# A change to a kernel

A Trainium2 kernel in Tile. Each change is traced through the code before it is run; then its result is given, and at the end why.

## The inputs

From the reference program:

~~~python
D_MODEL = 1024
BATCH = 1
SEQ = 1024
DEPTH = 1
MIX_WIDTH = D_MODEL
POOL_WIDTH = MIX_WIDTH // 2
POOL_WINDOWS = (2, 4, 8, 16)
N_POOL_GROUPS = len(POOL_WINDOWS)
POOL_GROUP_DIM = POOL_WIDTH // N_POOL_GROUPS
RET_WIDTH = MIX_WIDTH - POOL_WIDTH
RET_HEADS = 4
RET_HEAD_DIM = RET_WIDTH // RET_HEADS
RET_CHUNK = 128
ROPE_BASE = 10000.0
IN_WIDTH = POOL_WIDTH + 4 * RET_WIDTH
D_FF = 2816
EPS = 1e-6
kernel_name = "macaron_pool_retention_hybrid"
_drawn_inputs = setup_inputs
def setup_inputs(seed: int = 0) -> dict:
    key = jax.random.key(seed)
    ks = jax.random.split(key, 20)
    f32 = jnp.float32
    def nrm(k, shape, fan_in):
        return jax.random.normal(k, shape, f32) * (fan_in ** -0.5)
    def gain(k, shape):
        return 1.0 + 0.05 * jax.random.normal(k, shape, f32)
    L = DEPTH
    return {
        "x": jax.random.normal(ks[0], (BATCH, SEQ, D_MODEL), f32),
        "ffn1_norm": gain(ks[1], (L, D_MODEL)),
        "ffn1_w1": nrm(ks[2], (L, D_MODEL, D_FF), D_MODEL),
        "ffn1_w3": nrm(ks[3], (L, D_MODEL, D_FF), D_MODEL),
        "ffn1_w2": nrm(ks[4], (L, D_FF, D_MODEL), D_FF),
        "mix_norm": gain(ks[5], (L, D_MODEL)),
        "w_in": nrm(ks[6], (L, D_MODEL, IN_WIDTH), D_MODEL),
        "pool_w": nrm(ks[7], (L, N_POOL_GROUPS, POOL_GROUP_DIM, POOL_GROUP_DIM), POOL_GROUP_DIM),
        "pool_scale": gain(ks[8], (L, POOL_WIDTH)),
        "ret_norm": gain(ks[9], (L, RET_WIDTH)),
        "w_out": nrm(ks[10], (L, MIX_WIDTH, D_MODEL), MIX_WIDTH),
        "ffn2_norm": gain(ks[11], (L, D_MODEL)),
        "ffn2_w1": nrm(ks[12], (L, D_MODEL, D_FF), D_MODEL),
        "ffn2_w3": nrm(ks[13], (L, D_MODEL, D_FF), D_MODEL),
        "ffn2_w2": nrm(ks[14], (L, D_FF, D_MODEL), D_FF),
        "final_norm": gain(ks[15], (D_MODEL,)),
    }
def setup_inputs(seed=0):
    import zlib
    import numpy as np
    out = dict(_drawn_inputs(seed))
    spreads = {}
    factors = {'ret_norm': 3.411, 'ffn2_norm': 3.474}
    for name, (base, spread) in spreads.items():
        noise = np.random.default_rng([zlib.crc32(name.encode()), seed]).standard_normal(out[name].shape)
        drawn = base * np.exp(spread * noise) if base else spread * noise
        out[name] = __import__('jax').numpy.asarray(drawn.astype(out[name].dtype))
    for name, factor in factors.items():
        out[name] = (out[name] * factor).astype(out[name].dtype)
    return out
~~~

## The kernel

This version passes the check below.

~~~python
from contextlib import ExitStack
from itertools import chain
import concourse.bass as bass
import concourse.tile as tile
from concourse import mybir
from concourse._compat import with_exitstack
F32 = mybir.dt.float32
F32R = mybir.dt.float32r
AF = mybir.ActivationFunctionType
ALU = mybir.AluOpType
PSUM = bass.MemoryType.PSUM
DRAM = bass.MemoryType.DRAM
P = 128
T = 1024
D = 1024
FF = 2816
NK = D // P
NF = FF // P
HT = 512
EPS = 1e-6
HEADS = 4
WINDOWS = (2, 4, 8, 16)
CHUNKS = [list(range(a, b)) for a, b in ((0, 4), (4, 10), (10, 16), (16, 22))]
U = 512
PAD = 16
@with_exitstack
def block(ctx, tc, a):
    nc = tc.nc
    const = ctx.enter_context(tc.tile_pool(name="const", bufs=1))
    wp = ctx.enter_context(tc.tile_pool(name="wp", bufs=3))
    up = ctx.enter_context(tc.tile_pool(name="up", bufs=1))
    rp = ctx.enter_context(tc.tile_pool(name="rp", bufs=1))
    pp = ctx.enter_context(tc.tile_pool(name="pp", bufs=8, space=PSUM))
    dp = ctx.enter_context(tc.tile_pool(name="dp", bufs=1, space=DRAM))
    ones = const.tile([P, P], F32R, name="ones")
    raw = wp.tile([P, U], F32, name="raw", tag="raw")
    nc.vector.memset(raw[:, :P], 1.0)
    nc.scalar.copy(ones, raw[:, :P])
    cols = const.tile([P, 40], F32, name="cols")
    g_ffn1, g_mix, g_ffn2, g_fin = (cols[:, 8 * i:8 * i + 8] for i in range(4))
    g_ret, s_pool = cols[:, 32:36], cols[:, 36:40]
    invc = const.tile([P, 16], F32, name="invc")
    def ps(n=HT):
        t = pp.tile([P, HT], F32, name="ps", tag="ps")
        return t[:, :n]
    def split(src, hi, lo, lo_eng=None):
        nc.scalar.copy(hi, src)
        (lo_eng or nc.vector).tensor_tensor(out=lo, in0=src, in1=hi.bitcast(F32), op=ALU.subtract)
    early = {}
    def fetch(*key, into=None):
        if key not in early:
            raw = wp.tile([P, U], F32, name="raw", tag="raw")
            nc.sync.dma_start(out=raw, in_=a[key[0]][key[1:]])
            early[key] = into or tuple(wp.tile([P, U], F32R, name="w" + p, tag="w" + p) for p in "hl")
            split(raw, *early[key])
    def unit(*key, then=None):
        fetch(*key)
        if then:
            fetch(*then)
        return early.pop(key)
    def mm3(out, l, r, start, stop):
        (lh, ll), (rh, rl) = l, r
        nc.tensor.matmul(out, lh, rh, start=start, stop=False)
        nc.tensor.matmul(out, ll, rh, start=False, stop=False)
        nc.tensor.matmul(out, lh, rl, start=False, stop=stop)
    def cut(pair, *idx):
        return tuple(x[idx] for x in pair)
    def halves(n=2):
        return [slice(i * T // n, (i + 1) * T // n) for i in range(n)]
    HV = halves()
    class Norm:
        def __init__(self, tmp):
            self.tmp = tmp
            self.r = rp.tile([P, T], F32, name="r", tag="r")
        def add(self, x, sl, first):
            if first:
                nc.scalar.activation(self.r[:, sl], x, AF.Square)
                return
            sq = self.tmp.tile([P, HT], F32, name="sq", tag="t0", bufs=2)[:, :sl.stop - sl.start]
            nc.scalar.activation(sq, x, AF.Square)
            nc.vector.tensor_tensor(out=self.r[:, sl], in0=self.r[:, sl], in1=sq, op=ALU.add)
        def finish(self, sl, tmp=None):
            r = self.r[:, sl]
            s = (tmp or self.tmp).tile([P, HT], F32, name="rs", tag="t1", bufs=2)[:, :sl.stop - sl.start]
            for _ in rstd(r, D, r, s):
                pass
    def rstd(sq, n, r, s, eng=nc.vector):
        w = r.shape[-1]
        def t(tag, dt=F32):
            return rp.tile([P, HT], dt, name=tag, tag=tag)[:, :w]
        hi, lo = t("n0", F32R), t("n1", F32R)
        split(sq, hi, lo)
        yield
        o = ps(w)
        nc.tensor.matmul(o, ones, hi, start=True, stop=False)
        nc.tensor.matmul(o, ones, lo, start=False, stop=True)
        v = t("n2")
        nc.vector.tensor_scalar(out=v, in0=o, scalar1=1.0 / n, scalar2=EPS, op0=ALU.mult, op1=ALU.add)
        nc.scalar.activation(r, v, AF.Abs_reciprocal_sqrt)
        eng.tensor_tensor(out=s, in0=r, in1=r, op=ALU.mult)
        eng.tensor_tensor(out=s, in0=s, in1=v, op=ALU.mult)
        eng.tensor_scalar(out=s, in0=s, scalar1=-0.5, scalar2=1.5, op0=ALU.mult, op1=ALU.add)
        eng.tensor_tensor(out=r, in0=r, in1=s, op=ALU.mult)
    def u_tile(k, pool=up):
        return tuple(pool.tile([P, T], F32R, name=f"u{p}{k}", tag=f"u{p}{k}") for p in "hl")
    def scale_split(x, gain, hi, lo):
        nc.scalar.activation(hi, x, AF.Copy, scale=gain)
        nc.vector.scalar_tensor_tensor(
            out=lo, in0=x, scalar=gain, in1=hi.bitcast(F32), op0=ALU.mult, op1=ALU.subtract
        )
    def ffn(pool, x, u, r, w13, w2, norm, done, feed=None, after=None, last=False):
        keys, at, per = [], 0, U // P
        for fbs in CHUNKS:
            keys += [(w13, fb, w, kk) for fb in fbs for kk in range(2) for w in range(2)]
            keys += [(w2, at + i) for i in range(NK * len(fbs) // per)]
            at += NK * len(fbs) // per
        follow = dict(zip(keys, keys[1:] + [after]))
        def weights(*key):
            return unit(*key, then=follow[key])
        if feed:
            fetch(*keys[0])
            feed(0)
            follow[keys[0]] = None
        at = 0
        for ci, fbs in enumerate(CHUNKS):
            final = last and ci == len(CHUNKS) - 1
            g = {}
            for i, fb in enumerate(fbs):
                if last and i < 4:
                    g[fb] = u_tile(i)
                else:
                    g[fb] = tuple(pool.tile([P, T], F32R, name=f"g{p}{i}", tag=f"g{p}{i}") for p in "hl")
                acc = [[ps() for _ in HV] for _ in range(2)]
                for kk in range(2):
                    for w in range(2):
                        wu = weights(w13, fb, w, kk)
                        for k in range(4):
                            kb = 4 * kk + k
                            if feed and ci == i == w == 0 and kb < NK - 1:
                                feed(kb + 1)
                            st = cut(wu, slice(None), slice(k * P, k * P + P))
                            for h, sl in enumerate(HV):
                                mm3(acc[w][h], st, cut(u[kb], slice(None), sl), kb == 0, kb == NK - 1)
                    if norm:
                        norm.pop(0)()
                for h, sl in enumerate(HV):
                    s = pool.tile([P, HT], F32, name="s", tag="t0", bufs=2)
                    b = pool.tile([P, HT], F32, name="b", tag="t1", bufs=2)
                    nc.vector.tensor_tensor(out=s, in0=acc[0][h], in1=r[:, sl], op=ALU.mult)
                    nc.scalar.activation(s, s, AF.Silu)
                    nc.vector.tensor_tensor(out=b, in0=acc[1][h], in1=r[:, sl], op=ALU.mult)
                    nc.gpsimd.tensor_tensor(out=b, in0=s, in1=b, op=ALU.mult)
                    split(b, *cut(g[fb], slice(None), sl))
            tiles = [(d, fb) for d in range(NK) for fb in fbs]
            kept = {}
            def down(i):
                if i in kept:
                    return kept[i]
                if not final:
                    return weights(w2, at + i)
                if i < 3:
                    return unit(w2, at + i, then=(w2, at + i + 1) if i < 2 else None)
                if i % 2:
                    kept["u"] = u_tile(*[(4,), (5,), (6,), (7,), (0, ux)][(i - 3) // 2])
                fetch(w2, at + i, into=cut(kept["u"], slice(None), slice((i - 3) % 2 * U, (i - 3) % 2 * U + U)))
                kept[i] = unit(w2, at + i)
                return kept[i]
            runs = [[HV[0]], [slice(512, 768)], [slice(768, 1024)]] if final else [HV]
            for ri, sls in enumerate(runs):
                for i, (d, fb) in enumerate(tiles):
                    if i % per == 0:
                        wu = down(i // per)
                    if fb == fbs[0]:
                        acc = [ps(sl.stop - sl.start) for sl in sls]
                    st = cut(wu, slice(None), slice(i % per * P, i % per * P + P))
                    for o, sl in zip(acc, sls):
                        mm3(o, st, cut(g[fb], slice(None), sl), fb == fbs[0], fb == fbs[-1])
                    if fb != fbs[-1]:
                        continue
                    for o, sl in zip(acc, sls):
                        nc.vector.scalar_tensor_tensor(
                            out=x[d][:, sl], in0=o, scalar=0.5, in1=x[d][:, sl], op0=ALU.mult, op1=ALU.add
                        )
                        if ci == len(CHUNKS) - 1:
                            done(d, sl)
                    if final and (ri > 0 and d == 3 or d == NK - 1 and ri == len(runs) - 1):
                        done(None, runs[ri - 1 if d == 3 else ri][0])
            at += NK * len(fbs) // per
    h_dram = dp.tile([NK, P, T], F32, name="h_dram", tag="h_dram")
    f1 = tc.tile_pool(name="f1", bufs=1, reuse_waits="tile")
    pool = f1.__enter__()
    x = [pool.tile([P, T], F32, name=f"x{k}", tag=f"x{k}") for k in range(NK)]
    u = [u_tile(k) for k in range(NK)]
    n1 = Norm(pool)
    nc.scalar.dma_start(out=cols, in_=a["cols"])
    nc.scalar.dma_start(out=invc, in_=a["invc"])
    nc.sync.dma_start(out=x[0][:, HV[0]], in_=a["x"][0, :, HV[0]])
    def feed1(k):
        if k == 0:
            nc.sync.dma_start(out=x[0][:, HV[1]], in_=a["x"][0, :, HV[1]])
        for n in range(1, 3) if k == 0 else (2 * k + 1, 2 * k + 2):
            if n < NK:
                nc.sync.dma_start(out=x[n], in_=a["x"][n])
        for sl in HV:
            scale_split(x[k][:, sl], g_ffn1[:, k:k + 1], u[k][0][:, sl], u[k][1][:, sl])
    def norm1():
        for k in range(NK):
            for sl in HV:
                n1.add(x[k][:, sl], sl, k == 0)
        n1.finish(HV[0])
    um = []
    nm = [None]
    def done1(d, sl):
        if not um:
            um.extend(u_tile(k) for k in range(NK))
            nm[0] = Norm(pool)
        nc.gpsimd.dma_start(out=h_dram[d, :, sl], in_=x[d][:, sl])
        scale_split(x[d][:, sl], g_mix[:, d:d + 1], um[d][0][:, sl], um[d][1][:, sl])
        nm[0].add(x[d][:, sl], sl, d == 0)
    ffn(pool, x, u, n1.r, "f1_w13", "f1_w2", [norm1, lambda: n1.finish(HV[1])], done1, feed1, ("w_t", 3, 0))
    f1.__exit__(None, None, None)
    u, r = um, nm[0].r
    cr = tc.tile_pool(name="cr", bufs=1, reuse_waits="tile", side="right")
    cpool = cr.__enter__()
    ma = tc.tile_pool(name="ma", bufs=1, reuse_waits="tile")
    pool = ma.__enter__()
    cat = [None] * 8
    cosr = pool.tile([P, T], F32, name="cosr")
    sinr = pool.tile([P, T], F32, name="sinr")
    rcol = const.tile([P, NK], F32, name="rcol")
    r_dram = dp.tile([1, T], F32, name="r_dram", tag="r_dram")
    blks = [("w_t", b, kk) for b in (3, 2, 1, 0, 4, 8, 12, 5, 9, 13, 6, 10, 14, 7, 11, 15) for kk in range(2)]
    follow = dict(zip(blks, blks[1:] + [("w_o", 0, 1)]))
    follow["w_t", 12, 1] = ("w_v", 0, 0)
    follow["w_t", 14, 1] = ("w_v", 1, 0)
    def proj(blk, evac, late=None):
        acc = [ps() for _ in HV]
        for kk in range(2):
            wu = unit("w_t", blk, kk, then=follow["w_t", blk, kk])
            for k in range(4):
                kb = 4 * kk + k
                st = cut(wu, slice(None), slice(k * P, k * P + P))
                for h, sl in enumerate(HV):
                    mm3(acc[h], st, cut(u[kb], slice(None), sl), kb == 0, kb == NK - 1)
                if kb == 3 and late:
                    late()
                if kb < NK - 1:
                    yield
        for h, sl in enumerate(HV):
            evac(sl, acc[h])
        yield
    def run(gen, n=None):
        while n is None or n > 0:
            if next(gen, run) is run:
                return
            n = None if n is None else n - 1
    def proj_v(pair):
        vh = pool.tile([P, NK, 256], F32R, name="vh", tag="vh")
        vl = pool.tile([P, NK, 256], F32R, name="vl", tag="vl")
        for t0 in (0, 4):
            acc = [ps(256) for _ in range(4)]
            for q in range(4):
                last = ("w_t", 5 + 2 * pair, 0) if t0 else ("w_v", pair, 0)
                wu = unit("w_v", pair, q, then=("w_v", pair, q + 1) if q < 3 else last)
                for kb in (2 * q, 2 * q + 1):
                    rhs = cut(wu, slice(None), slice(kb % 2 * 256, kb % 2 * 256 + 256))
                    for i, o in enumerate(acc):
                        tb = t0 + i
                        mm3(o, cut(u[kb], slice(None), slice(tb * P, tb * P + P)), rhs, kb == 0, kb == NK - 1)
            for i, o in enumerate(acc):
                tb = t0 + i
                scale_split(o, rcol[:, tb:tb + 1], vh[:, tb], vl[:, tb])
        return vh, vl
    def rope(name):
        n = 2 if name == "q" else 1
        w, bufs = (HT, 3) if name == "q" else (T, 2)
        out = [
            tuple(pool.tile([P, w], F32R, name=name + p, tag=name + p, bufs=bufs) for p in "hl") for _ in range(n)
        ]
        todo = []
        def evac(sl, o):
            e = pool.tile([P, HT], F32, name="e", tag="e", bufs=2)
            f = pool.tile([P, HT], F32, name="f", tag="t1", bufs=2)
            nc.vector.tensor_tensor(out=e, in0=o, in1=cosr[:, sl], op=ALU.mult)
            nc.scalar.copy(f[0:64], o[64:128])
            nc.scalar.copy(f[64:128], o[0:64])
            nc.gpsimd.tensor_tensor(out=f, in0=f, in1=sinr[:, sl], op=ALU.mult)
            nc.gpsimd.tensor_tensor(out=e, in0=e, in1=f, op=ALU.add)
            todo.append((e, cut(out[0], slice(None), sl) if n == 1 else out[sl.start // HT]))
        def late():
            for e, pair in todo:
                split(e, *pair)
        return out, evac, late
    def gate():
        sg = pool.tile([P, T], F32, name="sg", tag="sg", bufs=2)
        def evac(sl, o):
            nc.vector.tensor_tensor(out=sg[:, sl], in0=o, in1=r[:, sl], op=ALU.mult)
            nc.scalar.activation(sg[:, sl], sg[:, sl], AF.Silu)
        return sg, evac
    acc, parts, decs = {}, {}, {}
    def scores(hd, h, j):
        if hd not in decs:
            decs[hd] = pool.tile([P, T], F32, name="dec", tag="dec", bufs=1)
            nc.sync.dma_start(out=decs[hd], in_=a["decay"][hd])
        q, k = qs[hd][h], ks[hd][0]
        at = max(0, j * P - h * HT)
        n, off = HT - at, h * HT + at - j * P
        s = ps(n)
        mm3(s, cut(k, slice(None), slice(j * P, j * P + P)), cut(q, slice(None), slice(at, HT)), True, True)
        e = pool.tile([P, HT], F32, name="p", tag="t0", bufs=2)[:, :n]
        ph = pool.tile([P, HT], F32R, name="ph", tag="ph", bufs=2)[:, :n]
        pl = pool.tile([P, HT], F32R, name="pl", tag="pl", bufs=2)[:, :n]
        nc.vector.tensor_tensor(out=e, in0=s, in1=decs[hd][:, off:off + n], op=ALU.mult)
        split(e, ph, pl)
        parts[hd, h, j] = (ph, pl), at
    def values(hd, h, j):
        if j == 0:
            acc[hd, h] = ps()
        p, at = parts.pop((hd, h, j))
        vs = slice(hd % 2 * P, hd % 2 * P + P)
        mm3(acc[hd, h][:, at:], cut(vs_of[hd // 2], slice(None), j, vs), p, j == 0, j == 4 * h + 3)
    def close(hd, h):
        if h == 0:
            if hd == HEADS - 1:
                cat[4 + hd] = u_tile(7)
            else:
                cat[4 + hd] = tuple(cpool.tile([P, T], F32R, name=f"c{p}{hd}") for p in "hl")
        sl, o = HV[h], acc.pop((hd, h))
        eng = nc.vector if hd == HEADS - 1 and h else nc.gpsimd
        sq, y, ro = (pool.tile([P, HT], F32, name=n, tag=n, bufs=1) for n in ("sq", "y", "ro"))
        nc.scalar.activation(sq, o, AF.Square)
        nc.vector.scalar_tensor_tensor(
            out=y, in0=o, scalar=g_ret[:, hd:hd + 1], in1=sgs[hd][:, sl], op0=ALU.mult, op1=ALU.mult
        )
        yield from rstd(sq, P, ro, sq, eng)
        eng.tensor_tensor(out=y, in0=y, in1=ro, op=ALU.mult)
        yield
        split(y, *cut(cat[4 + hd], slice(None), sl))
    pool_dram = dp.tile([4, P, T], F32, name="pool_dram", tag="pool_dram")
    wpu = unit("pool_w")
    def pool_in(gi):
        w = WINDOWS[gi]
        t = pool.tile([P, PAD + T], F32, name="pu", tag="vh")
        nc.vector.memset(t[:, 0:PAD], 0.0)
        out = []
        def evac(sl, o):
            nc.vector.tensor_tensor(out=t[:, PAD + sl.start:PAD + sl.stop], in0=o, in1=r[:, sl], op=ALU.mult)
            if sl is not HV[-1]:
                return
            cur, step = t, 1
            for lv in range(gi + 1):
                nxt = pool.tile([P, PAD + T], F32, name="pw", tag=("vl", "dec")[lv % 2])
                lo = 2 << lv
                nc.vector.tensor_tensor(
                    out=nxt[:, lo:], in0=cur[:, lo:], in1=cur[:, lo - step:PAD + T - step], op=ALU.add
                )
                cur, step = nxt, step * 2
            x, s = t[:, PAD:], cur[:, PAD:]
            nc.vector.tensor_tensor(out=s[:, :w], in0=s[:, :w], in1=invc[:, :w], op=ALU.mult)
            nc.vector.tensor_tensor(out=x[:, :w], in0=s[:, :w], in1=x[:, :w], op=ALU.subtract)
            nc.vector.scalar_tensor_tensor(
                out=x[:, w:], in0=s[:, w:], scalar=1.0 / w, in1=x[:, w:], op0=ALU.mult, op1=ALU.subtract
            )
            hi, lo = tuple(pool.tile([P, T], F32R, name="e" + p, tag="k" + p, bufs=2) for p in "hl")
            split(x, hi, lo)
            out.extend((hi, lo))
        return out, evac
    def pool_out(gi, e):
        for h, sl in enumerate(HV):
            o = ps()
            mm3(o, cut(wpu, slice(None), slice(gi * P, gi * P + P)), cut(e, slice(None), sl), True, True)
            s = pool.tile([P, HT], F32, name="po", tag="t0", bufs=2)
            nc.scalar.activation(s, o, AF.Copy, scale=s_pool[:, gi:gi + 1])
            nc.gpsimd.dma_start(out=pool_dram[gi, :, sl], in_=s)
    es = {}
    begun = []
    for n, gi in enumerate((3, 2, 1, 0)):
        es[gi], ev = pool_in(gi)
        begun.append(proj(gi, ev))
        run(begun[-1], NK - 1)
        if n < 2:
            nm[0].finish(HV[n], pool)
        if n > 0:
            run(chain(*begun))
            begun = []
        if n == 1:
            nc.sync.dma_start(out=cosr, in_=a["cos"])
            nc.sync.dma_start(out=sinr, in_=a["sin"])
            nc.gpsimd.tensor_tensor(out=cosr, in0=cosr, in1=r, op=ALU.mult)
            nc.gpsimd.tensor_tensor(out=sinr, in0=sinr, in1=r, op=ALU.mult)
            nc.sync.dma_start(out=r_dram, in_=r[0:1, :])
            nc.sync.dma_start(out=rcol, in_=r_dram.rearrange("o (c p) -> p (o c)", p=P))
    qs, ks, sgs, vs_of = {}, {}, {}, {}
    def heads_proj(hd):
        qs[hd], eq, late = rope("q")
        yield from proj(4 + hd, eq)
        ks[hd], ek, late_k = rope("k")
        yield from proj(8 + hd, ek, late)
        sgs[hd], eg = gate()
        yield from proj(12 + hd, eg, late_k)
    first = heads_proj(0)
    pool_out(3, es[3])
    run(first, NK)
    pool_out(2, es[2])
    run(first, NK)
    pool_out(1, es[1])
    run(first)
    vs_of[0] = proj_v(0)
    pool_out(0, es[0])
    wo = {}
    def w_out(d, kbs, then=None):
        if d not in wo:
            wo[d] = [ps() for _ in HV], {}
        acc, wus = wo[d]
        for kb in kbs:
            if kb // 4 != wus.get("at"):
                wus["at"], wus["w"] = kb // 4, unit("w_o", d, kb // 4, then=then if kb == kbs[-1] else None)
            st = cut(wus["w"], slice(None), slice(kb % 4 * P, kb % 4 * P + P))
            first = not wus.get("begun")
            wus["begun"] = True
            for h, sl in enumerate(HV):
                mm3(acc[h], st, cut(cat[kb], slice(None), sl), first, kb == kbs[-1] and kb == order[-1])
            yield
        wus.pop("at")
    order = (4, 5, 0, 1, 2, 3, 6, 7)
    def pool_back():
        for gi in range(4):
            cat[gi] = u_tile(gi)
            for sl in HV:
                raw = wp.tile([P, U], F32, name="raw", tag="raw")
                nc.sync.dma_start(out=raw, in_=pool_dram[gi, :, sl])
                split(raw, cat[gi][0][:, sl], cat[gi][1][:, sl])
                yield
    steps = [(hd, h, j) for hd in range(HEADS) for h in range(2) for j in range(4 * (h + 1))]
    closing = []
    scores(*steps[0])
    for i, (hd, h, j) in enumerate(steps):
        if h == j == 0:
            if hd < 3:
                fill = heads_proj(hd + 1)
            else:
                back = pool_back()
                fill = chain(*(w_out(d, kbs) for kbs in (order[:2], order[2:7]) for d in range(2)))
        if i + 1 < len(steps):
            scores(*steps[i + 1])
        run(fill, 2 if hd < 3 else 1)
        if hd == 3:
            run(back, 2)
        values(hd, h, j)
        closing = [(due + 2, c) if due == i and not run(c, 1) else (due, c) for due, c in closing]
        if j == 4 * h + 3:
            closing = [(i + 2, close(hd, h))] + [c for c in closing if c[0] > i]
            run(closing[0][1], 1)
            if h:
                run(fill)
                if hd == 1:
                    vs_of[1] = proj_v(1)
    fill = w_out(2, order[:7])
    for _, c in reversed(closing):
        run(fill, 3)
        run(c)
    run(fill)
    ma.__exit__(None, None, None)
    ux = ctx.enter_context(tc.tile_pool(name="ux", bufs=1, reuse_waits="tile"))
    f2 = ctx.enter_context(tc.tile_pool(name="f2", bufs=1, reuse_waits="tile"))
    y = [f2.tile([P, 2, T], F32, name=f"y{k}", tag=f"y{k}") for k in range(NK // 2)]
    x = [y[k // 2][:, k % 2] for k in range(NK)]
    for k in range(NK):
        nc.gpsimd.dma_start(out=x[k], in_=h_dram[k])
    u = [u_tile(k, up if 4 <= k < 7 else ux) for k in range(NK)]
    n2 = Norm(f2)
    for d in range(NK):
        run(w_out(d, order[7:] if d < 3 else order, ("f2_w13", 0, 0, 0) if d == NK - 1 else None))
        for h, sl in enumerate(HV):
            nc.vector.tensor_tensor(out=x[d][:, sl], in0=wo[d][0][h], in1=x[d][:, sl], op=ALU.add)
            scale_split(x[d][:, sl], g_ffn2[:, d:d + 1], u[d][0][:, sl], u[d][1][:, sl])
            n2.add(x[d][:, sl], sl, d == 0)
    cr.__exit__(None, None, None)
    pool = ctx.enter_context(tc.tile_pool(name="f3", bufs=1, reuse_waits="tile", side="right"))
    nf = [None]
    def done2(d, sl):
        if nf[0] is None:
            nf[0] = Norm(pool)
        if d is not None:
            nf[0].add(x[d][:, sl], sl, d == 0)
            return
        nf[0].finish(sl)
        for k in range(NK):
            nc.vector.scalar_tensor_tensor(
                out=x[k][:, sl], in0=x[k][:, sl], scalar=g_fin[:, k:k + 1], in1=nf[0].r[:, sl],
                op0=ALU.mult, op1=ALU.mult,
            )
            if k % 2:
                nc.sync.dma_start(out=a["out"][k - 1:k + 1, :, sl].rearrange("k p t -> p k t"), in_=y[k // 2][:, :, sl])
    ffn(pool, x, u, n2.r, "f2_w13", "f2_w2", [lambda sl=sl: n2.finish(sl) for sl in HV], done2, last=True)
def _tables(np):
    f = np.float32
    half = 64
    inv = f(1.0) / (f(10000.0) ** (np.arange(0, P, 2, dtype=f) / f(P)))
    ang = np.arange(T, dtype=f)[:, None] * inv[None, :]
    cos, sin = np.cos(ang).astype(f).T, np.sin(ang).astype(f).T
    cos2 = np.concatenate([cos, cos], 0)
    sin2 = np.concatenate([-sin, sin], 0)
    lg = np.log1p(-np.exp2(f(-5.0) - np.arange(HEADS, dtype=f))).astype(f).astype(np.float64)
    rel = np.arange(T)[None, :] - np.arange(P)[:, None]
    dec = np.exp(lg[:, None, None] * np.maximum(rel, 0)[None]) * (rel >= 0)[None] * float(P) ** -0.5
    invc = np.tile((1.0 / np.arange(1, 17)).astype(f)[None], (P, 1))
    return cos2, sin2, dec.astype(f), invc
def _arrange(np, i):
    c = np.ascontiguousarray
    def lhs(w):
        k, n = w.shape
        return c(w.reshape(2, 4, P, n // P, P).transpose(3, 0, 2, 1, 4).reshape(n // P, 2, P, U))
    def w13(w1, w3):
        return c(np.stack([lhs(w1), lhs(w3)], 1))
    def w2(w):
        b = w.reshape(NF, P, NK, P)
        out = []
        for fbs in CHUNKS:
            t = b[fbs].transpose(2, 0, 1, 3).reshape(-1, P, P)
            out.append(t.reshape(-1, 4, P, P).transpose(0, 2, 1, 3).reshape(-1, P, U))
        return c(np.concatenate(out, 0))
    w_in = i["w_in"][0]
    pool, q, k, v, g = (w_in[:, 512 * j:512 * j + 512] for j in range(5))
    wt = np.concatenate([lhs(pool), lhs(q), lhs(k), lhs(g)], 0)
    wv = v.reshape(4, 2, P, 2, 256).transpose(3, 0, 2, 1, 4).reshape(2, 4, P, U)
    colv = lambda z: z.reshape(-1, P).T
    cols = np.concatenate(
        [colv(i[n]) for n in ("ffn1_norm", "mix_norm", "ffn2_norm", "final_norm", "ret_norm", "pool_scale")], 1
    )
    cos2, sin2, dec, invc = _tables(np)
    return {
        "x": c(i["x"][0].T.reshape(NK, P, T)),
        "cols": c(cols),
        "f1_w13": w13(i["ffn1_w1"][0], i["ffn1_w3"][0]),
        "f1_w2": w2(i["ffn1_w2"][0]),
        "w_t": c(wt),
        "w_v": c(wv),
        "pool_w": c(i["pool_w"][0].transpose(1, 0, 2).reshape(P, 512)),
        "w_o": lhs(i["w_out"][0]),
        "f2_w13": w13(i["ffn2_w1"][0], i["ffn2_w3"][0]),
        "f2_w2": w2(i["ffn2_w2"][0]),
        "cos": c(cos2),
        "sin": c(sin2),
        "decay": c(dec),
        "invc": c(invc),
    }
def kernel(**inputs):
    import numpy as np
    import concourse.bacc as bacc
    from concourse.bass_utils import run_bass_kernel_spmd
    arrays = _arrange(np, {n: np.asarray(v) for n, v in inputs.items()})
    nc = bacc.Bacc("TRN2", target_bir_lowering=False, num_devices=1)
    args = {
        n: nc.dram_tensor(f"in_{n}", v.shape, mybir.dt.from_np(v.dtype), kind="ExternalInput").ap()
        for n, v in arrays.items()
    }
    args["out"] = nc.dram_tensor("out_y", (NK, P, T), F32, kind="ExternalOutput").ap()
    with tile.TileContext(nc) as tc:
        block(tc, args)
    r = run_bass_kernel_spmd(nc, [{f"in_{n}": v for n, v in arrays.items()}], core_ids=[0])
    y = r.results[0]["out_y"]
    return np.ascontiguousarray(y.reshape(D, T).T).reshape(1, T, D)
~~~

## The check

Each version is built for the chip and then run in the instruction-level simulator with its race detector on. The run must end, and the outputs must be finite and agree with the reference within bounds. A version can fail by a data race, a semaphore race, a deadlock, NaN or inf, wrong values, a read of memory that it has not written, or a refusal by the build. The simulator fills memory that was never written with NaN and refuses most reads of bytes that still belong to an earlier tile. Tile gives a tile its slot at its first write; tiles of one tag take their slots in the order in which the code first writes them, while other ready work may be reordered; a deadlock over slots is found when the kernel is built.

## Change 1, to the kernel above

~~~diff
--- before.py
+++ after.py
@@ -138,6 +138,8 @@
                             kb = 4 * kk + k
                             if feed and ci == i == w == 0 and kb < NK - 1:
                                 feed(kb + 1)
+                                if kb in (1, 2):
+                                    fetch(*keys[kb])
                             st = cut(wu, slice(None), slice(k * P, k * P + P))
                             for h, sl in enumerate(HV):
                                 mm3(acc[w][h], st, cut(u[kb], slice(None), sl), kb == 0, kb == NK - 1)
@@ -198,9 +200,8 @@
     def feed1(k):
         if k == 0:
             nc.sync.dma_start(out=x[0][:, HV[1]], in_=a["x"][0, :, HV[1]])
-        for n in range(1, 3) if k == 0 else (2 * k + 1, 2 * k + 2):
-            if n < NK:
-                nc.sync.dma_start(out=x[n], in_=a["x"][n])
+        for n in range(1 if k == 0 else k + 2, min(k + 3, NK)):
+            nc.sync.dma_start(out=x[n], in_=a["x"][n])
         for sl in HV:
             scale_split(x[k][:, sl], g_ffn1[:, k:k + 1], u[k][0][:, sl], u[k][1][:, sl])
     def norm1():
@@ -242,7 +243,7 @@
                 st = cut(wu, slice(None), slice(k * P, k * P + P))
                 for h, sl in enumerate(HV):
                     mm3(acc[h], st, cut(u[kb], slice(None), sl), kb == 0, kb == NK - 1)
-                if kb == 3 and late:
+                if kb == 5 and late:
                     late()
                 if kb < NK - 1:
                     yield
@@ -408,21 +409,23 @@
     vs_of[0] = proj_v(0)
     pool_out(0, es[0])
     wo = {}
-    def w_out(d, kbs, then=None):
-        if d not in wo:
-            wo[d] = [ps() for _ in HV], {}
-        acc, wus = wo[d]
+    early_kb, rest = (4, 5), (0, 1, 2, 3, 6)
+    calls = [(d, kbs) for kbs in (early_kb, rest) for d in range(2)]
+    calls += [(d, range(7)) for d in (2, 3)] + [(d, (7,)) for d in range(4)] + [(d, range(NK)) for d in range(4, NK)]
+    plan = [("w_o", d, n) for d, kbs in calls for n in dict.fromkeys(kb // 4 for kb in kbs)] + [("f2_w13", 0, 0, 0)]
+    def w_out(d, kbs):
+        begun = d in wo
+        if not begun:
+            wo[d] = [ps() for _ in HV]
+        at = None
         for kb in kbs:
-            if kb // 4 != wus.get("at"):
-                wus["at"], wus["w"] = kb // 4, unit("w_o", d, kb // 4, then=then if kb == kbs[-1] else None)
-            st = cut(wus["w"], slice(None), slice(kb % 4 * P, kb % 4 * P + P))
-            first = not wus.get("begun")
-            wus["begun"] = True
+            if kb // 4 != at:
+                at, wu = kb // 4, unit(*plan.pop(0), then=plan[0])
+            st = cut(wu, slice(None), slice(kb % 4 * P, kb % 4 * P + P))
             for h, sl in enumerate(HV):
-                mm3(acc[h], st, cut(cat[kb], slice(None), sl), first, kb == kbs[-1] and kb == order[-1])
+                mm3(wo[d][h], st, cut(cat[kb], slice(None), sl), not begun, kb == NK - 1)
+            begun = True
             yield
-        wus.pop("at")
-    order = (4, 5, 0, 1, 2, 3, 6, 7)
     def pool_back():
         for gi in range(4):
             cat[gi] = u_tile(gi)
@@ -440,14 +443,14 @@
                 fill = heads_proj(hd + 1)
             else:
                 back = pool_back()
-                fill = chain(*(w_out(d, kbs) for kbs in (order[:2], order[2:7]) for d in range(2)))
+                fill = chain(*(w_out(*call) for call in calls[:4]))
         if i + 1 < len(steps):
             scores(*steps[i + 1])
+        if hd == 3:
+            run(back, 1)
         run(fill, 2 if hd < 3 else 1)
-        if hd == 3:
-            run(back, 2)
         values(hd, h, j)
-        closing = [(due + 2, c) if due == i and not run(c, 1) else (due, c) for due, c in closing]
+        closing = [(due + (3 if hd < 3 else 4), c) if due == i and not run(c, 1) else (due, c) for due, c in closing]
         if j == 4 * h + 3:
             closing = [(i + 2, close(hd, h))] + [c for c in closing if c[0] > i]
             run(closing[0][1], 1)
@@ -455,7 +458,7 @@
                 run(fill)
                 if hd == 1:
                     vs_of[1] = proj_v(1)
-    fill = w_out(2, order[:7])
+    fill = chain(w_out(*calls[4]), w_out(*calls[5]))
     for _, c in reversed(closing):
         run(fill, 3)
         run(c)
@@ -470,9 +473,9 @@
     u = [u_tile(k, up if 4 <= k < 7 else ux) for k in range(NK)]
     n2 = Norm(f2)
     for d in range(NK):
-        run(w_out(d, order[7:] if d < 3 else order, ("f2_w13", 0, 0, 0) if d == NK - 1 else None))
+        run(w_out(*calls[6 + d]))
         for h, sl in enumerate(HV):
-            nc.vector.tensor_tensor(out=x[d][:, sl], in0=wo[d][0][h], in1=x[d][:, sl], op=ALU.add)
+            nc.vector.tensor_tensor(out=x[d][:, sl], in0=wo[d][h], in1=x[d][:, sl], op=ALU.add)
             scale_split(x[d][:, sl], g_ffn2[:, d:d + 1], u[d][0][:, sl], u[d][1][:, sl])
             n2.add(x[d][:, sl], sl, d == 0)
     cr.__exit__(None, None, None)
~~~

### Trace

1. Hunks in order.
   - ffn gains `fetch(*keys[kb])` at kb 1 and 2 of the first feed pass (tags raw, wh, wl, 3 slots each).
   - feed1 issues its x DMAs on another schedule.
   - proj calls `late()` at kb 5 instead of 3 (tags e, qh/ql, kh/kl).
   - w_out takes its weights from `plan` and its calls from `calls`, and `wo[d]` is now a plain list of two PSUM tiles.
   - In the step loop `run(back, 1)` moves ahead of the fill, and a closing advances by 3 or 4 (tags sq, y, ro; cat).
   - The tail fill now also opens wo[3], two more banks of the 8-slot tag ps.
   - The d loop calls `calls[6 + d]` and reads `wo[d][h]`.

2. ffn prefetch. keys[0..3] are (w13,0,0,0), (w13,0,1,0), (w13,0,0,1), (w13,0,1,1). With keys[0] in use, kb=1 fetches keys[1] and kb=2 fetches keys[2], so three wh/wl slots are live. `weights(keys[1])` finds both itself and its follower in `early`. `weights(keys[2])` fetches keys[3] as the fourth tile, whose slot was last read by keys[0]'s matmuls, already emitted. No key is fetched twice, because `if key not in early` guards it.

3. feed1. k=0 loads the second half of x[0], then x[1] and x[2] from range(1,3). k=1 gives range(3,4); k=5 gives range(7,8); k=6 gives range(8,8) and k=7 gives range(9,8), both empty. Each x[k] is loaded before feed1(k) reads it.

4. Does `late` still precede the scores that read ks? A proj takes 8 nexts, so heads_proj takes 24, two per step over 12 steps. The last step of a head emits `scores(*steps[i + 1])` before its own fill, after 22 nexts. The gate proj covers nexts 17 to 24, and kb 5 is next 22. The split of k is therefore emitted exactly in time. The q split lands at next 14, before k's evac at 16 takes the two e slots. The q slots (3) need head hd's first half released, and its last scores was emitted at local step 2.

5. Does the plan match execution? calls holds (0,45), (1,45), (0,01236), (1,01236), (2,0..6), (3,0..6), four (d,(7,)), then 4..7 full. The plan starts (0,1),(1,1),(0,0),(0,1),(1,0),(1,1), and blks ends by prefetching `("w_o", 0, 1)`, which is plan[0]. `*plan.pop(0)` is evaluated before `plan[0]`. After (7,1) the follower is f2_w13's first key, so the index never runs out. In the d loop, 6+d gives (d,(7,)) for d<4 and the full calls for d=4..7. `start` is true only at a d's first kb, for both halves, since `begun = True` follows the h loop; `stop` falls on kb 7, each d's last. Each wo tile is its own bank, so one group's start clears no other's written-bits (the Trainium skill's PSUM page: a first matmul clears bits over its bank).

6. Are the cat halves written before the fill reads them? For hd=3, back puts cat[0] at i=36,37, cat[1] at 38,39, cat[2] at 40,41, cat[3] at 42,43. Fill uses kb 0 at 40, 1 at 41, 2 at 42, 3 at 43 (back runs first) and 6 at 44. close(2,1) starts at 35, steps at 37 with hd=3 so +4, and splits at 41. 41 is before 44. cat[5] is complete at 28.

7. The y tag has one slot. Formerly close(0,1) split y at 15, before close(1,0) started. Now it splits at 16, while close(1,0) writes a new y at 15. Is that a slot deadlock? The late split needs only `y*ro` from i=13; it needs nothing from the new y. The vector write must be reordered behind the vector half of the split. The base does the same kind of crossing: pool_in(2)'s `nc.vector.memset(t[:, 0:PAD], 0.0)` is emitted while pu(3)'s evac, also on vector, comes later, and vh has one slot. The data graph has no cycle, so ready work passes the blocked write. The same holds at 27/28 and 39/41; in the last, close(3,0)'s second stage is emitted just before close(2,1)'s split, which still depends on none of it.

8. Does the filter `c[0] > i` drop an unfinished generator? `run` always returns None, so each due entry is bumped past i, and nothing is ever dropped. At i=47 the list holds all 8 closings, 7 of them exhausted; close(3,0) finished at 45.

9. That count matters for PSUM. `for _, c in reversed(closing)` reaches close(3,1) last, after up to 24 fill nexts, and the fill has 14. So wo[2] and wo[3] are both opened before rstd's `o = ps(w)` in close(3,1). wo[0..3] hold all 8 banks, and o is the ninth. Does anything free a bank without o?
   - wo[0][1] needs cat[7]'s second half, which needs o: blocked.
   - wo[0][0] needs only `cut(cat[7], slice(None), HV[0])`, split at i=45. Its kb 7 matmuls touch no byte that close(3,1) writes.
   - Its weight ("w_o",0,1) is prefetched with (3,1), and earlier wp slots are released by matmuls that can run.
   - Its reader adds into x[0][:, HV[0]], so x[0] must be available.

10. x[0]'s space. In tag order ma is about cosr 0-4, sinr 4-8, vh 8-16, t1 16-20, vl 20-28, dec 28-32, kh 32-40, kl 40-48, t0 48-52, qh/ql 52-64, e 64-68, sg 68-76, ph/pl 76-84, sq/y/ro 84-90 KiB. ux takes 40 KiB and f2's y0 then lies at about 40-48, over kl, last read by scores(3,1,7). f2's four y tiles end near 72, clear of sq, y and ro. The x[0] DMA therefore does not wait for close(3,1).

11. So the chain is: kb 7 on wo[0][0], add into x[0] first half, bank released, o written, cat[7] second half, wo[0][1], and so on. It requires the o matmul to be passed by PE work emitted later, and dependencies to be kept by region rather than by whole tile. The first is reordering of ready work, since o is the only blocked write. The second is suggested by the code's half-wise splits (`x[0][:, HV[0]]` loaded apart) but the printed lines do not prove it; the Trainium skill does not say. If cat[7] were tracked whole, the build would report a slot deadlock here. Tiles at d=4 come after o in code order and find wo[0..3] draining.

12. Earlier PSUM pressure for hd=3: wo[0], wo[1] (4), one acc, two scores and one o make 8, all but wo transient. New operands are the same engines and memories as before; no new DMA path or dtype appears, and SBUF does not grow.

13. Weighing. Values, prefetch keys and start/stop flags all agree. The riskiest new access is the ninth PSUM tile in close(3,1) with all banks held by wo; it is closed by `mm3(wo[d][h], st, cut(cat[kb], slice(None), sl), ...)` for h=0, which reads only the finished half. The forecast is a pass, with deadlock as the main alternative.

Verdict before the run: it passes the check (chance of passing: 62 in 100).

### Result

The version deadlocked.

~~~text
DeadlockException: Deadlock detected!
Tile ps_7884 (needed by I-7885, InstMatmult from kernel.py::95) is waiting for a slot of tag 'ps' (without tag= or offset=, a tile's tag is its name) of pool 'pp' (bufs=8); all of that tag's slots are held by ps_7430, ps_7431, ps_7498, ps_7499, ps_7772, ps_7773, ps_7828, ps_7829.
Tile wh_7979 (needed by I-7981, InstTensorCopy from kernel.py::47) is waiting for a slot of tag 'wh' (without tag= or offset=, a tile's tag is its name) of pool 'wp' (bufs=3); all of that tag's slots are held by wh_7862, wh_7935, wh_7955.
Tile raw_8057 (needed by I-8058, InstDMACopy from kernel.py::53) is waiting for a slot of tag 'raw' (without tag= or offset=, a tile's tag is its name) of pool 'wp' (bufs=3); all of that tag's slots are held by raw_7977, raw_8001, raw_8027.
If the tiles on a line above must be live at the same time, raise bufs= for their tag or give some of them another tag.
  line 562, in kernel: with tile.TileContext(nc) as tc:
~~~

## Trying a fix

Step 9 found it: ps_7884, needed by I-7885, is likely close(3,1)'s `o = ps(w)`, the ninth tile; the eight holders, ps_7430 to ps_7829, match wo[0..3]. Step 11's way out fails. The repair must finish close(3,1) before wo[3] opens, at the tail's eighth next.

~~~diff
--- before.py
+++ after.py
@@ -460,6 +460,6 @@
                     vs_of[1] = proj_v(1)
     fill = chain(w_out(*calls[4]), w_out(*calls[5]))
-    for _, c in reversed(closing):
-        run(fill, 3)
+    for _, c in closing:
+        run(fill, 7)
         run(c)
     run(fill)
~~~

`closing` holds its newest entry, close(3,1), first. Seven nexts run exactly wo[2]'s seven blocks, so `o` meets six wo banks and is released before wo[3] takes two. The second pass emits all of wo[3]; the other closings are exhausted. The plan order and space stay as they were. What remains is a later fault behind the deadlock, such as a race around the single y slot, and that seems unlikely. Chance of passing: 88 in 100.

The patched version read memory that it had not written, or went out of bounds.

~~~text
RuntimeError: Attempt to read data for sbuf tensor x7_89 (id: 17) accessed memory that's uninitialized
~~~

### A second try, on top of the first

The deadlock is gone, so the first cause and patch held; a fault that it hid now shows. The message names x7_89, the x[7] tile that feed1 loads. `norm.pop(0)()` calls `norm1` after kk=0, when feed 0 to 4 have been emitted, and `norm1` squares all eight x[k]. The old feed1 issued x[7] at k=3, from (2 * k + 1, 2 * k + 2). The changed range issues 1 and 2 at k=0, then 3, 4, 5, 6 at k=1 to 4, and x[7] only at k=5, after that read. Step 3 compared the loads with feed1(k) alone. All loads must precede `norm1`. One more tile of lead gives 1, 2, 3 and then 4 to 7 at k=1 to 4, still one each. Delaying `norm1` instead would crowd r's first use.

~~~diff
--- before.py
+++ after.py
@@ -201,5 +201,5 @@
         if k == 0:
             nc.sync.dma_start(out=x[0][:, HV[1]], in_=a["x"][0, :, HV[1]])
-        for n in range(1 if k == 0 else k + 2, min(k + 3, NK)):
+        for n in range(1 if k == 0 else k + 3, min(k + 4, NK)):
             nc.sync.dma_start(out=x[n], in_=a["x"][n])
         for sl in HV:
~~~

At k=4 the range is (7, 8), and feed 4 comes at kb=3 of w=0, before `norm1`; for k of 5 and more it is empty, so each tile is loaded once and before every reader. No tile, slot or byte is added. Recounting the hd=3 fill finds cat[0] to cat[6] written before use, and the k split lands at next 22 as needed. Another hidden fault, likely a race, is the remaining risk. Chance of passing: 88 in 100.

The patched version passed the check.

The pass confirms both repairs together: at most six wo banks plus `o` before wo[3] opens, and x[7] issued before `norm1`. The patched version was not run on a chip. The patch cures both faults. It gives up wo[3]'s seven blocks as filler ahead of close(3,1), and one tile of the later spacing of the x loads. The other hunks passed only in company; no run tested one alone.

## Why change 1 failed

The first fault follows from the slot rule: a tile's first write waits for a free slot, and all eight `ps` slots were held by groups that still lacked kb 7. The build refused to let the first halves finish early; the message does not say why. Before the change the tail fill opened only `wo[2]` ahead of close(3,1), which left room for `o`.

The second fault was hidden because the build never ended. Its rule is that Tile makes a read wait only for writes that come earlier in the code. A load issued after `norm1` is no producer for it, so `n1.add` reads x[7] from bytes that nothing has written. The old pairs `(2 * k + 1, 2 * k + 2)` brought in every tile by k=3, and `norm1` follows feed 4. That lead protected the norm as well as `scale_split`.

On a chip. The build stops while the instructions are being ordered, so no program exists and nothing reaches a chip.

The trace in hindsight. Step 9 had the right place and count: "wo[0..3] hold all 8 banks, and o is the ninth." Steps 10 and 11 then escaped through `wo[0][0]`, whose kb 7 matmuls and add into x[0] would have to run early and free a bank. Step 11 itself says that the printed lines "do not prove it", yet step 13 calls the access "closed". The run shows that the escape fails, not which of its assumptions was wrong. An unproved escape should not have outweighed that count.

Step 3 checked each load against `feed1(k)` and left out the other early reader of x. `norm.pop(0)()` stands inside the kk loop, so `norm1` runs between feed 4 and feed 5.

Step 7's reordering around the single `y` slot and step 8's seven exhausted entries hold. The patched version keeps that order of `y` writes and passes.

To carry over. When a change opens one more accumulator pair in a PSUM tag, count the tiles live at each later first write of that tag. If the count passes `bufs` and the holders' last term depends on that write, forecast a deadlock unless a printed line proves that one holder can finish first. When a change delays loads, check them against every reader of the tile, callbacks included.
